# A change to a kernel

A Trainium2 kernel in raw Bass. Each change is traced through the code before it is run; then its result is given, and at the end why.

## The inputs

From the reference program:

~~~python
D_MODEL = 1024
BATCH = 1
SEQ = 128
DEPTH = 1
DEC_BATCH = 1
DEC_SEQ = 256
PAST_LEN = 128
GRID_W = 64
ATTN_HEADS = 8
KV_HEADS = 2
HEAD_DIM = 64
ATTN_WIDTH = ATTN_HEADS * HEAD_DIM
KV_WIDTH = KV_HEADS * HEAD_DIM
ROPE_THETA = 10000.0
Q_BLOCK = 128
GLA_HEADS = 4
GLA_DK = 64
GLA_DV = 128
GLA_K_WIDTH = GLA_HEADS * GLA_DK
GLA_V_WIDTH = GLA_HEADS * GLA_DV
GLA_GATE_RANK = 16
GLA_TAU = 16.0
GLA_CHUNK = 64
N_BRANCHES = 2
IN_WIDTHS = (ATTN_WIDTH, KV_WIDTH, KV_WIDTH, GLA_K_WIDTH, GLA_K_WIDTH, GLA_V_WIDTH, GLA_V_WIDTH,
             2 * GLA_GATE_RANK, N_BRANCHES * D_MODEL)
IN_TOTAL = (ATTN_WIDTH + 2 * KV_WIDTH + 2 * GLA_K_WIDTH + 2 * GLA_V_WIDTH
            + 2 * GLA_GATE_RANK + N_BRANCHES * D_MODEL)
N_GROUPS = 4
EXPERTS_PER_GROUP = 8
N_EXPERTS = N_GROUPS * EXPERTS_PER_GROUP
D_EXPERT = 256
TOP_K_INNER = 2
DEEPNORM_ALPHA = (2.0 * DEPTH) ** 0.25
DEEPNORM_BETA = (8.0 * DEPTH) ** -0.25
LN_EPS = 1e-6
RMS_EPS = 1e-6
~~~

The reference program's inputs, by name, type and shape:

~~~text
x_prompt: float32 [1, 128, 1024]
x_sample: float32 [1, 256, 1024]
cache_k: float32 [1, 1, 128, 2, 64]
cache_v: float32 [1, 1, 128, 2, 64]
state_gla_fwd: float32 [1, 1, 4, 64, 128]
state_gla_bwd: float32 [1, 1, 4, 64, 128]
c: float32 [1, 1024]
c_ctx: float32 [1024]
w_ada: float32 [1, 1024, 6144]
b_ada: float32 [1, 6144]
w_in: float32 [1, 1024, 4384]
q_norm: float32 [1, 64]
k_norm: float32 [1, 64]
gla_w_gate: float32 [1, 2, 16, 256]
gla_b_gate: float32 [1, 2, 256]
gla_norm: float32 [1, 128]
w_br_attn: float32 [1, 512, 1024]
w_br_gla: float32 [1, 512, 1024]
w_out: float32 [1, 1024, 1024]
ln1_g: float32 [1, 1024]
ln1_b: float32 [1, 1024]
router_group_w: float32 [1, 1024, 4]
router_group_b: float32 [1, 4]
router_expert_w: float32 [1, 1024, 32]
router_expert_b: float32 [1, 32]
exp_w_gate: float32 [1, 32, 1024, 256]
exp_w_up: float32 [1, 32, 1024, 256]
exp_w_down: float32 [1, 32, 256, 1024]
ln2_g: float32 [1, 1024]
ln2_b: float32 [1, 1024]
~~~

## The kernel

This version passes the check below. Parts that the changes do not touch are left out, as marked.

~~~python
import numpy as np
from contextlib import ExitStack
import concourse.bass as bass
from concourse import mybir
fp32 = mybir.dt.float32
u32 = mybir.dt.uint32
ALU = mybir.AluOpType
ACT = mybir.ActivationFunctionType
AX = mybir.AxisListType
P = 128
D = 1024
KT = D // P
N_LAT, N_CTX, N_PAST = 256, 128, 128
LAT_TILES, TILES = N_LAT // P, (N_LAT + N_CTX) // P
CTX = TILES - 1
TOKENS = TILES * P
HALF = 512
HEADS, KV, HD = 8, 2, 64
GH, DK, DV = 4, 64, 128
PAIRS = GH // 2
CHUNK = 64
# ... lines 22 to 34 left out
KVL = 2 * KV * HD + 2 * RANK
# ... lines 36 to 40 left out
for _n, _w in CONSTS.items():
# ... lines 42 to 46 left out
def constants():
# ... lines 48 to 60 left out
    rows = np.arange(P)
# ... lines 62 to 77 left out
    for k in range(TOPK):
        for i in range(TILES):
            ids[:, k, i, 0] = k * TOKENS + i * P + rows + 1
            ids[:, k, i, 1] = i * P + rows + 1
    put("ids", ids)
    put("half", rows // SLOT_ROWS - 2.0)
    put("mhalf", np.full((P, 8), -0.5))
    c[:, NCONST:] = 2 * np.arange(TOKENS)[None] + (rows // SLOT_ROWS)[:, None]
    return c
# ... lines 87 to 93 stand in the diff
AFTER[4] += [("z", 0), ("lr", 1), ("kprep", 1)]
AFTER[5] += [("z", 1), ("lr", 2), ("kprep", 2)]
AFTER[6] += [("kT", 0), ("kT", 1), ("z", 2), ("cum", 0)]
AFTER[7] += [("kT", 2), ("kT", 3), ("tr", 0), ("cum", 1)]
AFTER[8] += [("tr", 1), ("at", 0), ("cum", 2)]
AFTER[9] += [("intra", 0), ("tr", 2), ("at", 1)]
AFTER[10] += [("intra", 1), ("at", 2), ("qprep", 0)]
AFTER[11] += [("intra", 2), ("chainL", 0), ("chainC", 0), ("qprep", 1)]
# ... lines 102 to 133 stand in the diff
        self.at = {}
        uses = {b: 0 for b in range(len(banks))}
        for n, job in enumerate(jobs):
            b = n % len(banks)
            self.at[job] = (banks[b], full[b], read[b], uses[b])
            uses[b] += 1
    def bank(self, *job):
        return self.at[job][0]
    def claim(self, pe, *job):
        bank, _, read, k = self.at[job]
        if k:
            pe.wait_ge(read, k)
        return bank
    def filled(self, ins, *job):
        ins.then_inc(self.at[job][1], 1)
    def wait_full(self, eng, *job):
        bank, full, _, k = self.at[job]
        eng.wait_ge(full, k + 1)
        return bank
    def was_read(self, ins, *job):
        ins.then_inc(self.at[job][2], 1)
    def wait_read(self, eng, *job):
        eng.wait_ge(self.at[job][2], self.at[job][3] + 1)
def side_jobs():
    jobs = [("modc", 0), ("xT", 0, 0), ("xT", 0, 1)] + [("xT", i, g) for i in (1, 2) for g in range(2)]
    for kind, a in STEPS:
        if kind == "cum":
            jobs += [("cum", a), ("rest", a), ("decay", a)]
        elif kind == "tr":
            jobs += [("qgT", a), ("kgT", a)]
        elif kind == "at":
            jobs += [("at", a, 0), ("at", a, 1)]
        elif kind == "chainL":
            jobs += [("uL", a, d) for d in range(2) if a < 3]
        elif kind == "chainC":
# ... lines 169 to 175 stand in the diff
def main_jobs():
# ... lines 177 to 183 stand in the diff
    ctx = ExitStack()
    with ctx:
        def sb(name, shape, dt=fp32):
            return ctx.enter_context(nc.sbuf_tensor(name, shape, dt))
        def sem(name):
            return ctx.enter_context(nc.semaphore(name))
        cst = sb("cst", [P, NCONST])
        def const(name, a=0, b=None):
            return cst[:, CAT[name] + a:CAT[name] + (CONSTS[name] if b is None else b)]
# ... lines 193 to 204 left out
        part = PTr
# ... lines 206 to 213 left out
        negmax = sb("negmax", [P, 3])
        rowsum = sb("rowsum", [P, TILES, HEADS])
# ... lines 216 to 219 left out
        Y1 = sb("Y1", [P, TILES, 2, D])
# ... lines 221 to 233 left out
        kvl = carve(TILES, KVL)
        gqk = carve(TILES, 2, GH * DK)
        vg = carve(TILES, HALF)
        rg = carve(TILES, HALF)
# ... lines 238 to 248 left out
        qT = carve(TILES, 4, P)
        kTl = carve(N_LAT + N_PAST)
        kTc = carve(N_CTX)
        kc = carve(KV * HD)
        vc = carve(KV * HD)
        Pr = carve(4, 3 * P)
        early = [X[:, 8544:8544 + KT * HALF], X[:, 0:KT * HALF]]
        wout = [X[:, 10240:10240 + KT * HALF], X[:, 14336:14336 + KT * HALF]]
        hT = Y0
        x = Y2
        y2 = Y2[:, :, :].rearrange("p a b -> p (a b)")
        attnT = y2[:, 0:1536].rearrange("p (i k t) -> p i k t", i=TILES, k=4)
# ... lines 261 to 267 stand in the diff
        mT = Y0
        h2T = Y0
        xr = lambda i: Y2[:, i, :]
        tail = X[:, 18432:24576].rearrange("p (a s d) -> p a s d", a=3, s=2)
        g1b, sc2b, sh2b = tail[:, 0], tail[:, 1], tail[:, 2]
        ln1 = lambda j: Y1[:, j, 0, :]
# ... lines 274 to 340 left out
        mod_d = nc.dram_tensor("modulation_rows", [2, 8 * HALF], fp32).ap()
# ... lines 342 to 345 left out
        main = Banks(banks[0:2], full[0:2], read[0:2], main_jobs())
        side = Banks([banks[i] for i in (2, 3, 7)], [full[i] for i in (2, 3, 7)],
                     [read[i] for i in (2, 3, 7)], side_jobs())
# ... lines 349 to 351 left out
        S = {n: sem(n) for n in (
            "consts_in cond_in params_in states_in zeros_set cond_exp cond_silu x_normed pow_asked "
            "pow_done dve_step small_in kprepped qk_decayed at_masked intra_done gla_full gla_read "
            "negmax_ready q_ready pv_done gout_exp att_ready p_ready gated merged_ready mg_sig ln1_in h2_ready "
            "h2_stored exp_asked exp_done ln2_in both_ready rank_ready zeros_g lexp logg_ready "
            "onehot_ready tables_full idx_ready xTe_full xTe_ready gu_full silu_ready hid_ready hT_full "
# ... lines 358 to 361 left out
        xr_in = [sem(f"xr_in{i}") for i in range(TILES)]
# ... lines 363 to 370 left out
        O = {n: sem(f"over_{n}") for n in (
# ... lines 372 to 383 left out
        def load_part(eng, name, g, e, s, landed):
            src = T[name][0].rearrange("e (h p c) n -> p e h c n", h=2, p=P)
            eng.dma_start(ebuf[s][0][g].rearrange("p (h c) n -> p h c n", h=2), pick(src, e)).then_inc(landed, 16)
# ... lines 387 to 389 left out
        def load_down(eng, e, s, landed):
            if s == PARTED:
                for h in range(2):
                    eng.dma_start(ebuf[s][1][h], T["exp_w_down"][0, e, h * P:(h + 1) * P, :]).then_inc(landed, 16)
                return
            both_halves = whole[s][:, 2 * KD:3 * KD].rearrange("p (h n) -> p h n", h=2)
            src = T["exp_w_down"][0].rearrange("e (h p) n -> p e h n", p=P)
            eng.dma_start(both_halves, pick(src, e)).then_inc(landed, 16)
# ... lines 398 to 404 left out
        def settle(eng):
            eng.sem_inc(S["settled"], 1)
# ... lines 407 to 414 left out
        def _(sp):
            sp.dma_start(cst[:, :], T["consts"][:, 0:NCONST]).then_inc(S["consts_in"], 16)
            def small_loads():
                sp.wait_ge(S["zeros_set"], 3)
                sp.wait_ge(S["zeros_g"], 5)
                for dst, src in ((qnorm, T["q_norm"]), (knorm, T["k_norm"]), (gnorm, T["gla_norm"]),
                                 (zbias, T["gla_b_gate"].rearrange("a j n -> a (j n)"))):
                    sp.dma_start(dst[:, :], src.to_broadcast([P, dst.shape[1]])).then_inc(S["params_in"], 16)
                sp.dma_start(rbias[:, 0:GROUPS], T["router_group_b"].to_broadcast([P, GROUPS])).then_inc(S["params_in"], 16)
# ... lines 424 to 432 left out
                sp.dma_start(kc, T["cache_k"][0, 0].rearrange("t k d -> t (k d)")).then_inc(S["small_in"], 16)
                sp.dma_start(vc, T["cache_v"][0, 0].rearrange("t k d -> t (k d)")).then_inc(S["small_in"], 16)
                for d, src in enumerate((T["state_gla_fwd"], T["state_gla_bwd"])):
                    for hh in range(2):
                        sp.dma_start(Sl[hh * DK:(hh + 1) * DK, d, :, hh * DV:(hh + 1) * DV],
                                      src[0, 0].rearrange("(a b) d e -> b d a e", b=2)[hh]).then_inc(S["states_in"], 16)
            wi = T["w_in"][0].rearrange("(k p) n -> p k n", p=P)
            wa = T["w_ada"][0].rearrange("(p k) n -> p k n", k=KT)
            for j, (kind, n) in enumerate(WEIGHTS):
# ... lines 442 to 447 left out
                elif kind == "kvl":
                    w = buf[:, 0:KT * KVL].rearrange("p (k n) -> p k n", k=KT)
                    sp.dma_start(w[:, :, 0:2 * KV * HD], wi[:, :, OFF[1]:OFF[3]]).then_inc(w_in[j % 2], 16)
                    sp.dma_start(w[:, :, 2 * KV * HD:KVL], wi[:, :, OFF[7]:OFF[8]]).then_inc(w_in[j % 2], 16)
# ... lines 452 to 457 left out
                else:
                    w = buf.rearrange("p (m k n) -> p m k n", m=2, k=4)
                    cols = slice(n * HALF, (n + 1) * HALF)
                    for kv, src in enumerate(T["w_br_attn"][0].rearrange("(a k p) n -> a p k n", a=KV, p=HD)):
                        sp.dma_start(w[kv * HD:(kv + 1) * HD, 0], src[:, :, cols]).then_inc(w_in[j % 2], 16)
                    sp.dma_start(w[:, 1], T["w_br_gla"][0].rearrange("(k p) n -> p k n", p=P)[:, :, cols])\
                        .then_inc(w_in[j % 2], 16)
                if kind == "ada" and n == 0:
                    for i in range(TILES):
                        src = T["x_sample"][0, i * P:(i + 1) * P, :] if i < LAT_TILES else T["x_prompt"][0]
                        sp.dma_start(x[:, i, :], src).then_inc(x_in[i], 16)
# ... lines 469 to 472 left out
            sp.wait_ge(S["att_ready"], TILES)
            side.wait_read(sp, "gT", 1)
# ... lines 475 to 482 left out
            sp.wait_ge(w_free[(len(WEIGHTS) - 1) % 2], (len(WEIGHTS) + 1) // 2)
            sp.wait_ge(w_free[len(WEIGHTS) % 2], len(WEIGHTS) // 2)
# ... lines 485 to 496 left out
            side.wait_full(sp, "hT", TILES - 1, 1)
# ... lines 498 to 517 left out
            sp.dma_start(tokr, T["consts"][:, NCONST:]).then_inc(S["tok_in"], 16)
# ... lines 519 to 524 left out
            for i in range(TILES):
                sp.wait_ge(S["out_ready"], i + 1)
                dst = T["o_sample"][0, i * P:(i + 1) * P, :] if i < LAT_TILES else T["o_prompt"][0]
                sp.dma_start(dst, fin(i, 0)).then_inc(S["out_done"], 16)
            sp.wait_ge(S["out_done"], 16 * TILES)
        @block.gpsimd
        def _(pool):
# ... lines 532 to 579 left out
            def gather_rows(n):
                pool.indirect_dma_start(G[:, n % NSLOT, :], None, h2_d,
                                        bass.IndirectOffsetOnAxis(ap=gidx[:, n:n + 1], axis=0),
                                        bounds_check=2 * TOKENS - 1, oob_is_err=False).then_inc(g_in[n % NSLOT], 16)
# ... lines 584 to 595 left out
            pool.sem_inc(O["turn"], 1)
            def experts(r):
                pool.wait_ge(O["idx_ready"], r)
                settle(pool)
                with pool.Fori(0, NE) as it:
                    done = (r - 1) * NE + it + 1
# ... lines 602 to 605 left out
                    pool.wait_ge(O["gi_set"], done)
                    settle(pool)
                    pool.indirect_dma_start(Go, None, h2_d, bass.IndirectOffsetOnAxis(ap=gi[:, 0:1], axis=0),
                                            bounds_check=2 * TOKENS - 1, oob_is_err=False).then_inc(O["g_in"], 16)
                    pool.wait_ge(O["si_set"], done)
                    settle(pool)
                    pool.wait_ge(O["y_ready"], done)
# ... lines 613 to 616 left out
                    pool.wait_ge(O["scattered"], 16 * done)
                    settle(pool)
                    pool.sem_inc(O["turn"], 1)
                pool.sem_inc(S["round_done"], 1)
            for n in range(NSLOT, SENT + NSLOT + 2):
# ... lines 622 to 625 left out
                if m == CHECK:
                    pool.sem_inc(S["round_done"], 1)
# ... lines 628 to 634 left out
            pool.sem_inc(S["moe_done"], 1)
# ... lines 636 to 638 left out
        def _(dve):
# ... lines 640 to 646 left out
            def tell(ins, name):
                told[name] = told.get(name, 0) + 1
                ins.then_inc(S[name], 1)
                dve.wait_ge(S[name], told[name])
            powers = [0]
            def ask_power(out, in_, scale, shift):
                powers[0] += 1
                V.tensor_scalar(out, in_, scale, shift, ALU.mult, ALU.add).then_inc(S["pow_asked"], 1)
# ... lines 655 to 685 left out
            def rope(src, h, i):
# ... lines 687 to 690 left out
                v = src.rearrange("p (h a b c) -> p h a b c", h=h, a=2, b=2)
                o = t2[:, 0:n].rearrange("p (h a b c) -> p h a b c", h=h, a=2, b=2)
                for b in range(2):
                    step(V.tensor_tensor(o[:, :, :, b, :], v[:, :, :, 1 - b, :],
                                         sn[:, :, b, :].unsqueeze(1).to_broadcast([P, h, 2, w4]), ALU.mult))
                step(V.tensor_tensor(t1[:, 0:n], t1[:, 0:n], t2[:, 0:n], ALU.add))
# ... lines 697 to 704 stand in the diff
            step(V.tensor_scalar_add(conde[:, :, :], conde[:, :, :], 1.0))
            step(V.reciprocal(conde[:, :, :], conde[:, :, :]))
            dve.wait_ge(S["zeros_set"], 3)
            for s in range(2):
                ins = V.tensor_tensor(csil[:, :, s], cond[:, s, :], conde[:, s, :], ALU.mult)
                tell(ins, "cond_silu")
# ... lines 711 to 729 left out
            dve.wait_ge(S["params_in"], 16 * 7)
            def block_rows(hh):
                return slice(hh * DK, (hh + 1) * DK)
            gla_order = {2: 0, 0: 1, 1: 2}
            for kind, a in STEPS:
                if kind == "ada":
# ... lines 736 to 742 stand in the diff
                    ins = rms(k, KV, HD, 1.0 / HD, EPS, knorm[:, :])
                    if a < LAT_TILES:
                        step(ins)
                        rope(k, KV, a)
                        ins = V.tensor_copy(k, t1[:, 0:KV * HD])
                    tell(ins, "kprepped")
                elif kind == "qprep":
                    main.wait_read(dve, "proj", "q", 0, a)
# ... lines 751 to 786 left out
                elif kind in ("chainL", "chainC"):
# ... lines 788 to 793 left out
                    for d in range(2):
# ... lines 795 to 797 left out
                        for pr in range(PAIRS):
                            for hh in range(2):
                                rows, cols = block_rows(hh), slice(hh * DV, (hh + 1) * DV)
# ... lines 801 to 809 left out
                elif kind == "kT":
                    bank = side.wait_full(dve, "kT", a)
                    at_ = (2 if a == 3 else a) * P
                    side.was_read(V.tensor_copy(kTc if a == 2 else kTl[:, at_:at_ + P], bank[:, 0:P]), "kT", a)
# ... lines 814 to 832 left out
                elif kind == "score":
                    i, h = HEAD_JOBS[a]
                    w = 3 * P if i < LAT_TILES else P
                    bank = side.wait_full(dve, "score", a)
                    if a >= 3:
                        side.wait_read(dve, "score", a - 3)
                    V.tensor_reduce(negmax[:, a % 3:a % 3 + 1], bank[:, 0:w], AX.X, ALU.max, negate=True)\
                        .then_inc(S["negmax_ready"], 1)
                    if a % 2 == 1:
                        for n in (a - 1, a):
                            hn = HEAD_JOBS[n][1]
                            side.wait_read(dve, "score", n)
# ... lines 845 to 847 left out
                elif kind == "pT":
                    i, h = HEAD_JOBS[a]
                    w = 3 * P if i < LAT_TILES else P
                    bank = side.wait_full(dve, "pT", a)
                    if a >= 4:
                        dve.wait_ge(S["pv_done"], a // 2 - 1)
                    elif a == 0:
# ... lines 855 to 871 stand in the diff
                    dve.wait_ge(S["mod_in"], 16 * 6)
                    bank = main.wait_full(dve, "wo", n, i)
                    ins = V.tensor_tensor(x1(i)[:, cols], bank[:, :], g1b[:, stream(i), cols], ALU.mult)
                    main.was_read(ins, "wo", n, i)
                    main.wait_read(dve, "wo", n, i)
                    dve.wait_ge(xr_in[i], 16)
# ... lines 878 to 880 left out
                dve.wait_ge(S["ln1_in"], 32)
# ... lines 882 to 929 left out
            def tables(r):
# ... lines 931 to 945 left out
                rows, back, ready = (gidx, sidx, S["idx_ready"]) if isinstance(r, int) else (gidxo, sidxo, O["idx_ready"])
                V.tensor_tensor(rows[:, :], tmpi[:, 1, :], tabs[:, 1, :], ALU.add).then_inc(S["table_step"], 1)
                dve.wait_ge(S["table_step"], 5 * r + 4)
                V.tensor_tensor(back[:, :], tmpi[:, 0, :], tabs[:, 1, :], ALU.add).then_inc(ready, 1)
                V.tensor_scalar(rkj, rkj, -float(SLOT_ROWS), None, ALU.add).then_inc(S["table_step"], 1)
# ... lines 951 to 1034 left out
            for i in range(TILES - 1):
                dve.wait_ge(fin_in[i], 32)
                V.tensor_tensor(fin(i, 0), fin(i, 0), fin(i, 1), ALU.add).then_inc(S["added"], 1)
# ... lines 1038 to 1054 left out
        def _(act):
            A_ = nc.scalar.activation
            act.dma_start(cond[:, 0, :], T["c"][0].rearrange("(p k) -> p k", k=KT)).then_inc(S["cond_in"], 16)
            act.dma_start(cond[:, 1, :], T["c_ctx"].rearrange("(p k) -> p k", k=KT)).then_inc(S["cond_in"], 16)
            act.wait_ge(S["zeros_set"], 3)
            def bias_rows(n):
                act.dma_start(abias[0:2, n % 2, :],
                              T["b_ada"][0:1, n * HALF:(n + 1) * HALF].to_broadcast([2, HALF])).then_inc(b_in[n % 2], 16)
# ... lines 1063 to 1069 left out
            A_(conde[:, :, :], cond[:, :, :], ACT.Exp, scale=-1.0).then_inc(S["cond_exp"], 1)
            for n in (2, 3):
                main.wait_read(act, "ada", n - 2)
                bias_rows(n)
            for n in (4, 5):
                main.wait_read(act, "ada", n - 2)
                bias_rows(n)
            ada_block(4)
            side.wait_read(act, "modc", 0)
            for i in range(TILES):
                bank = side.wait_full(act, "xT", i, 0)
                for k in range(4):
                    ins = A_(hT[:, i, k, :], bank[:, k * P:(k + 1) * P], ACT.Identity,
# ... lines 1083 to 1100 stand in the diff
                    elif what == "z":
                        act.wait_ge(S["z_ready"], a + 1)
                        zz = kl[:, a].rearrange("p d n -> p (d n)")
                        A_(zz, zz, ACT.Exp).then_inc(S["lexp"], 1)
                        act.wait_ge(S["lexp"], 2 * a + 1)
                        A_(zz, zz, ACT.Ln, bias=1.0).then_inc(S["lexp"], 1)
# ... lines 1107 to 1120 left out
                    elif what == "at":
                        if a:
                            act.wait_ge(S["intra_done"], a)
                        for d in range(2):
                            bank = side.wait_full(act, "at", a, d)
                            b4 = bank[:, :].rearrange("p (h t) -> p h t", h=GH)
                            for c in range(2):
                                rows = slice(c * CHUNK, (c + 1) * CHUNK)
                                ins = A_(A[rows, d, :, rows], b4[rows, :, rows], ACT.Copy)
                            side.was_read(ins, "at", a, d)
                    elif what == "qT":
                        bank = side.wait_full(act, "qT", a)
                        side.was_read(A_(qT[:, a].rearrange("p j t -> p (j t)"), bank[:, :], ACT.Copy), "qT", a)
                    elif what == "gout":
                        main.wait_read(act, "proj", "rg", 0, a)
                        act.wait_ge(S["qk_decayed"], TILES)
                        A_(E[:, a].rearrange("p d n -> p (d n)"), rg[:, a, :], ACT.Exp, scale=-1.0)\
                            .then_inc(S["gout_exp"], 1)
# ... lines 1139 to 1172 stand in the diff
            for dst, n in ((g1b, 4), (sc2b, 8), (sh2b, 6)):
                for st in range(2):
                    act.dma_start(dst[:, st, :], mod_d[st:st + 1, (n - 4) * HALF:(n - 2) * HALF].to_broadcast([P, D]))\
                        .then_inc(S["mod_in"], 16)
            for o in range(2):
                for st in range(2):
# ... lines 1179 to 1196 stand in the diff
                    side.was_read(A_(h2T[:, i, 4 * g:4 * g + 4, :].rearrange("p k t -> p (k t)"), bank[:, :], ACT.Copy),
                                  "hT", i, g)
            act.wait_ge(S["h2_ready"], TILES)
            for j in range(2):
                act.dma_start(ln2(j), (T["ln2_g"], T["ln2_b"])[j].to_broadcast([P, D])).then_inc(S["ln2_in"], 16)
            act.wait_ge(S["exp_asked"], 1)
            A_(gtmp[:, :, :], gtmp[:, :, :], ACT.Exp).then_inc(S["exp_done"], 1)
            act.wait_ge(S["exp_asked"], 2)
            A_(rv[:, 3, :], rv[:, 3, :], ACT.Exp).then_inc(S["exp_done"], 1)
            def tokens(b, done):
                A_(xTe[:, b].rearrange("p k n -> p (k n)"), banks[0][:, :], ACT.Copy).then_inc(done, 1)
            def experts(r):
                with act.Fori(0, NE) as it:
# ... lines 1210 to 1212 left out
                    A_(xTo, banks[0][:, :], ACT.Copy).then_inc(O["xTe_ready"], 1)
                    act.wait_ge(O["gu_full"], n + 1)
                    settle(act)
                    A_(sgo, banks[5][:, 0:P], ACT.Silu).then_inc(O["silu_ready"], 1)
            act.wait_ge(S["xTe_full"], 1)
            tokens(0, S["xTe_ready"])
            for n in range(NE):
# ... lines 1220 to 1222 left out
                A_(sg, gub[n % 2][:, 0:P], ACT.Silu).then_inc(S["silu_ready"], 1)
# ... lines 1224 to 1229 left out
        def _(pe):
            mm, tp = nc.tensor.matmul, nc.tensor.transpose
            def weights(*w):
                j = WJ[w]
                pe.wait_ge(w_in[j % 2], WCOUNT[w])
                return W[:, j % 2, :]
            def used(ins, *w):
                ins.then_inc(w_free[WJ[w] % 2], 1)
            def modulation(n):
# ... lines 1239 to 1248 left out
                for k in range(KT):
                    j = k % 4
                    ins = mm(bank[32 * j:32 * j + 32, :], csil[:, k, :], w[:, k, :], start=k < 4, stop=k >= 4,
                             skip_group_check=True)
                main.filled(ins, "ada", n)
                if n < 2:
                    main.wait_full(pe, "ada", n)
                    used(pe.nop(), "ada", n)
            def columns(bank, at, n):
                main.wait_read(pe, "ada", n)
# ... lines 1259 to 1283 left out
            def project(kind, n, i):
                w = weights(kind, n)
                cols = KVL if kind == "kvl" else HALF
                w = w[:, 0:KT * cols].rearrange("p (k n) -> p k n", k=KT)
                if kind == "kvl":
                    for g in range(2):
                        side.wait_read(pe, "xT", i, g)
                bank = main.claim(pe, "proj", kind, n, i)
                for k in range(KT):
                    ins = mm(bank[:, 0:cols], hT[:, i, k, :], w[:, k, :], start=k == 0, stop=k == KT - 1)
                main.filled(ins, "proj", kind, n, i)
# ... lines 1295 to 1300 stand in the diff
                    main.wait_read(pe, "proj", "vg", 0, TILES - 1)
                for d in range(2):
                    for h in range(GH):
                        ins = mm(outb[a][:, h * DV:(h + 1) * DV], A[:, d, h, :], vg[:, a, h * DV:(h + 1) * DV],
                                 start=d == 0 and h == 0, stop=False, skip_group_check=True)
                ins.then_inc(S["intra_done"], 1)
            def chain(lat, a):
# ... lines 1308 to 1317 left out
                if lat or a:
                    for d, (tile, c) in enumerate(where):
                        for pr in range(PAIRS):
                            rows = slice(c * CHUNK, (c + 1) * CHUNK)
# ... lines 1322 to 1327 left out
                for d, (tile, c) in enumerate(where):
                    bank = side.claim(pe, name, a, d)
                    for pr in range(PAIRS):
                        rows = slice(c * CHUNK, (c + 1) * CHUNK)
# ... lines 1332 to 1336 left out
                    side.filled(ins, name, a, d)
            def four(job, src):
                bank = side.claim(pe, *job)
                for j in range(4):
                    ins = tp(bank[:, j * P:(j + 1) * P], src(j), ident)
# ... lines 1342 to 1356 stand in the diff
                        main.wait_read(pe, "proj", "kvl", 0, a)
                        bank = side.claim(pe, "lr", a)
                        side.filled(tp(bank[0:2 * RANK, 0:P], kvl[:, a, 2 * KV * HD:KVL], ident), "lr", a)
                    elif what == "z":
                        side.wait_read(pe, "lr", a)
# ... lines 1362 to 1383 left out
                    elif what == "at":
                        side.wait_read(pe, "qgT", a)
                        side.wait_read(pe, "kgT", a)
                        for d in range(2):
                            bank = side.claim(pe, "at", a, d)
                            for h in range(GH):
                                jj = 2 * d + h // 2
# ... lines 1391 to 1397 left out
                    elif what == "kT":
                        if a < TILES:
                            pe.wait_ge(S["kprepped"], a + 1)
                        bank = side.claim(pe, "kT", a)
                        side.filled(tp(bank[:, 0:P], kvl[:, a, 0:KV * HD] if a < TILES else kc, ident), "kT", a)
                    elif what == "qT":
                        pe.wait_ge(S["q_ready"], a + 1)
                        four(("qT", a), lambda jj: q[:, a, jj * P:(jj + 1) * P])
# ... lines 1406 to 1422 stand in the diff
                        bank = side.claim(pe, "pT", a)
                        for c in range(3 if ti < LAT_TILES else 1):
                            ins = tp(bank[:, c * P:(c + 1) * P], Pr[:, a % 4, c * P:(c + 1) * P], ident)
                        side.filled(ins, "pT", a)
                    elif what == "pv":
                        ti, h = HEAD_JOBS[2 * a]
                        for n in (2 * a, 2 * a + 1):
                            side.wait_read(pe, "pT", n)
                        if h == 0:
                            pe.wait_ge(S["gla_read"], ATT_ORDER[ti])
                        vals = [kvl[:, 0, KV * HD:], kvl[:, 1, KV * HD:], vc] if ti < LAT_TILES else [kvl[:, CTX, KV * HD:]]
                        for c, v in enumerate(vals):
                            for kv in range(KV):
                                rows = slice(kv * HD, (kv + 1) * HD)
                                ins = mm(outb[ti][rows, h * P:(h + 1) * P], v[:, rows],
# ... lines 1438 to 1472 stand in the diff
                pe.wait_ge(S["h2_ready"], i + 1)
                for g in range(2):
                    four(("hT", i, g), lambda jj: xr(i)[:, (4 * g + jj) * P:(4 * g + jj + 1) * P])
            for i in range(TILES):
                second_transposes(i)
                if i == 0:
                    bank = main.claim(pe, "router")
                for g in range(2):
                    side.wait_read(pe, "hT", i, g)
# ... lines 1482 to 1489 left out
            for i in range(1, TILES):
                ins = mm(bank[:, i * NE:TILES * NE], const("ones"), flat[:, 0:(TILES - i) * NE], start=False, stop=True,
                         skip_group_check=True)
# ... lines 1493 to 1508 left out
            def weight_table():
                for j in range(TOPK * TILES):
                    ins = mm(banks[4][:, 2 * NE:3 * NE], Rk[j], idrw[:, j], start=j == 0, stop=j == TOPK * TILES - 1,
                             skip_group_check=True)
                return ins
            def tokens(rows, done):
# ... lines 1515 to 1517 left out
                ins.then_inc(done, 1)
            def gate_up(bank, x_, w, done):
                wg, wu = ebuf[w][0]
                for k in range(KT):
# ... lines 1522 to 1527 left out
                    for a, b, rhs in parts:
                        for hh in range(2):
                            ins = mm(bank[hh * 64:hh * 64 + 64, a:b], x_[:, c, h * 64:h * 64 + 64],
                                     rhs(hh), start=k == 0 and a == 0, stop=k == KT - 1,
                                     skip_group_check=True)
                ins.then_inc(done, 1)
            def down(wd, done, hT_=None):
                hT_ = hidT if hT_ is None else hT_
                for hh in range(2):
                    for o in range(2):
                        ins = mm(banks[6][o * 64:o * 64 + 64, :], hT_[:, hh * 64:hh * 64 + 64],
                                 wd[hh][:, o * HALF:(o + 1) * HALF], start=hh == 0, stop=hh == 1,
                                 skip_group_check=True)
                ins.then_inc(done, 1)
# ... lines 1542 to 1563 left out
            def residual(i, h):
                mm(acc[i][h][:, :], alphaI, x1(i)[:, h * HALF:(h + 1) * HALF], start=True, stop=False,
                   skip_group_check=True)
# ... lines 1567 to 1570 left out
            def experts(r):
# ... lines 1572 to 1577 left out
                with pe.Fori(0, NE) as it:
                    done = (r - 1) * NE + it + 1
                    pe.wait_ge(O["g_in"], 16 * done)
                    settle(pe)
                    tokens(Go, O["xTe_full"])
                    pe.wait_ge(O["w_in"], 32 * done)
                    settle(pe)
                    pe.wait_ge(O["xTe_ready"], done)
                    settle(pe)
                    gate_up(banks[5], xTo.rearrange("p (k n) -> p k n", k=4), OVER, O["gu_full"])
                    pe.wait_ge(O["hid_ready"], done)
                    settle(pe)
                    tp(banks[1][:, 0:P], hido, ident).then_inc(O["hT_full"], 1)
                    pe.wait_ge(O["hT_ready"], done)
                    settle(pe)
                    pe.wait_ge(O["d_in"], 16 * done)
                    settle(pe)
                    down(ebuf[OVER][1], O["y_full"], hidTo)
                    pe.wait_ge(O["y_ready"], done)
# ... lines 1597 to 1605 left out
            for n in range(NE):
                if n == CHECK:
                    overflow(pe, experts)
                    pe.nop().then_inc(S["slots_done"], 1)
# ... lines 1610 to 1631 left out
            for i in range(TILES):
# ... lines 1633 to 1635 left out
                for h in range(2):
                    for k in range(1 if i < TILES - 1 else TOPK):
                        mm(acc[i][h][:, :], ident, fin(i, k)[:, h * HALF:(h + 1) * HALF], start=False, stop=False,
                           skip_group_check=True)
# ... lines 1640 to 1657 left out
    for n, shape in _OUTS:
# ... lines 1659 to 1662 left out
~~~

## The check

Each version is built for the chip and then run in the instruction-level simulator with its race detector on. The run must end, and the outputs must be finite and agree with the reference within bounds. A version can fail by a data race, a semaphore race, a deadlock, NaN or inf, wrong values, a read of memory that it has not written, or a refusal by the build. The simulator fills memory that was never written with NaN and refuses most reads of bytes that still belong to an earlier tile.

## Change 1, to the kernel above

~~~diff
--- before.py
+++ after.py
@@ -87,7 +87,10 @@
 WEIGHTS = ([("ada", n) for n in range(2)]
            + [(x, 0) for x in ("kvl", "gqk", "vg", "q", "rg")] + [("mg", n) for n in range(4)]
            + [("br", n) for n in range(2)])
-PROJ = [(x, n, i) for x, n in WEIGHTS if x in ("kvl", "gqk", "vg", "q", "rg", "mg") for i in range(TILES)]
+MGC = 4
+PROJ = [(x, n, i) for x, n in WEIGHTS if x in ("kvl", "gqk", "vg", "q", "rg") for i in range(TILES)] \
+    + [("mg", n, c) for n in range(4) for c in range(MGC)]
+FIRST_MG = 5 * TILES
 HEAD_JOBS = [(i, h) for i in (2, 0, 1) for j in range(HEADS // KV) for h in (j, j + HEADS // KV)]
 AFTER = {j: [] for j in range(len(PROJ))}
 AFTER[3] += [("lr", 0), ("kprep", 0)]
@@ -102,32 +105,32 @@
 AFTER[12] += [("chainL", 1), ("chainC", 1), ("qprep", 2)]
 AFTER[13] += [("chainL", 2)]
 AFTER[14] += [("chainL", 3), ("qT", 2), ("qT", 0), ("qT", 1), ("gout", 2)]
-AFTER[16] += [("gT", 2)]
-AFTER[17] += [("gout", 0)]
-AFTER[19] += [("gT", 0)]
-AFTER[20] += [("gout", 1)]
-AFTER[22] += [("gT", 1)]
+AFTER[17] += [("gT", 2), ("gout", 0)]
+AFTER[20] += [("gT", 0), ("gout", 1)]
+AFTER[23] += [("gT", 1)]
 LAG = 2
 PAIRED = HEADS // KV
 ATT_ORDER = {2: 1, 0: 2, 1: 3}
 for _m in range(len(HEAD_JOBS) // 2 + LAG):
-    _j = min(15 + _m, len(PROJ) - 1)
+    _j = FIRST_MG + _m
     for _n in (2 * _m - 2, 2 * _m - 1):
         if 0 <= _n < len(HEAD_JOBS):
             AFTER[_j] += [("pT", _n)]
-    for _n in (2 * _m, 2 * _m + 1):
-        if _n < len(HEAD_JOBS):
-            AFTER[_j] += [("score", _n)]
+    AFTER[_j][0:0] = [("score", _n) for _n in (2 * _m, 2 * _m + 1) if _n < len(HEAD_JOBS)]
     if 0 <= _m - LAG:
         AFTER[_j] += [("pv", _m - LAG)]
         if (_m - LAG) % PAIRED == PAIRED - 1:
             AFTER[_j] += [("aout", HEAD_JOBS[2 * (_m - LAG)][0])]
 for _n, _j in zip(range(4, 12), (1, 3, 5, 7, 9, 11, 12, 14)):
-    AFTER[_j + 1].insert(0, ("rows", _n))
     AFTER[_j].insert(0, ("ada", _n))
+AFTER[8].insert(0, ("rows", 0))
+AFTER[15].append(("rows", 1))
 for _j, _i in ((14, 2), (17, 0), (20, 1)):
     AFTER[_j] += [("gout2", _i)]
     AFTER[_j + 1] += [("gout3", _i)]
+SIG_JOB = FIRST_MG + 12
+SIG_BULK = (slice(0, 4), slice(8, 12), slice(4, 8), slice(12, 13))
+SIG_READY = [2] * 4 + [4, 5, 6, 7]
 STEPS = [x for j in range(len(PROJ)) for x in AFTER[j]]
 class Banks:
     def __init__(self, banks, full, read, jobs):
@@ -169,7 +172,6 @@
             jobs += [("uC", a, d) for d in range(2)]
         elif kind in ("lr", "z", "kT", "qT", "gT", "pT", "score", "rows"):
             jobs += [(kind, a)]
-    jobs += [("mT", i, g) for i in range(TILES) for g in range(2)]
     jobs += [("hT", i, g) for i in range(TILES) for g in range(2)]
     jobs += [("rank",), ("count",)]
     return jobs
@@ -177,7 +179,7 @@
     jobs = [("ada", n) for n in range(4)]
     for j, x in enumerate(PROJ):
         jobs += [("proj",) + x] + [step for step in AFTER[j] if step[0] == "ada"]
-    jobs += [("br", n, i, m) for n in range(2) for i in range(TILES) for m in range(2)]
+    jobs += [("br", c, m) for c in range(KT) for m in range(2)]
     jobs += [("wo", n, i) for i in range(TILES) for n in range(2)] + [("router",)]
     return jobs
 def program(nc, T):
@@ -261,7 +263,7 @@
         glaT = y2[:, 1536:3072].rearrange("p (i k t) -> p i k t", i=TILES, k=4)
         t1 = glaT[:, 0, :, :].rearrange("p k t -> p (k t)")
         t2 = glaT[:, 1, :, :].rearrange("p k t -> p (k t)")
-        mgs = Y1
+        mgs = Y1[:, :, :, :].rearrange("p i m n -> p (i m n)").rearrange("p (c t) -> p c t", c=2 * KT)
         adabuf = Y1[:, :, :, :].rearrange("p i m n -> p (i m n)")[:, 0:KT * HALF]
         merged = lambda i: Y1[:, i, 0, :]
         x1 = lambda i: Y1[:, i, 1, :]
@@ -697,8 +699,8 @@
             def modulation(n):
                 bank = main.wait_full(dve, "ada", n)
                 dve.wait_ge(b_in[n % 2], 16 * (n // 2 + 1))
-                if n >= 8:
-                    dve.wait_ge(S["mod_stored"], 16 * (n - 7))
+                if n == 11:
+                    dve.wait_ge(S["mod_stored"], 16 * 4)
                 ins = V.tensor_tensor(part[:, n % 4, :], bank[:, :], abias[:, n % 2, :], ALU.add)
                 main.was_read(ins, "ada", n)
             dve.wait_ge(S["cond_exp"], 1)
@@ -736,7 +738,10 @@
                     modulation(a)
                 elif kind == "rows":
                     bank = side.wait_full(dve, "rows", a)
-                    side.was_read(V.tensor_scalar_add(part[0:2, a % 4, :], bank[0:2, :], float(a // 2 == 4)), "rows", a)
+                    for r in range(4):
+                        rows = slice(32 * r, 32 * r + 2)
+                        ins = V.tensor_scalar_add(part[rows, 3, :], bank[rows, :], float((4 * a + 4 + r) // 2 == 4))
+                    side.was_read(ins, "rows", a)
                 elif kind == "kprep":
                     main.wait_read(dve, "proj", "kvl", 0, a)
                     k = kvl[:, a, 0:KV * HD]
@@ -855,17 +860,16 @@
                         dve.wait_ge(S["mod_stored"], 16 * 8)
                     ins = V.tensor_copy(PTr[:, a % 4, 0:w], bank[:, 0:w])
                     side.was_read(ins, "pT", a)
-            for n in range(2):
-                for i in range(TILES):
-                    gate = [mgs[:, i, m, n * HALF:(n + 1) * HALF] for m in range(2)]
-                    if n == 0:
-                        dve.wait_ge(S["mg_sig"], i + 1)
-                    for m in range(2):
-                        bank = main.wait_full(dve, "br", n, i, m)
-                        ins = V.tensor_tensor(gate[m], bank[:, :], gate[m], ALU.mult)
-                        main.was_read(ins, "br", n, i, m)
-                        main.wait_read(dve, "br", n, i, m)
-                    tell(V.tensor_tensor(gate[0], gate[0], gate[1], ALU.add), "merged_ready")
+            for c in range(KT):
+                dve.wait_ge(S["mg_sig"], SIG_READY[c])
+                for m in range(2):
+                    gate = mgs[:, m * KT + c, :]
+                    bank = main.wait_full(dve, "br", c, m)
+                    ins = V.tensor_tensor(gate, bank[:, 0:TOKENS], gate, ALU.mult)
+                    main.was_read(ins, "br", c, m)
+                    main.wait_read(dve, "br", c, m)
+                by_tile = [mgs[:, m * KT + c, :].rearrange("p (i t) -> p i t", i=TILES) for m in range(2)]
+                tell(V.tensor_tensor(mT[:, :, c, :], by_tile[0], by_tile[1], ALU.add), "merged_ready")
             for i in range(TILES):
                 for n in range(2):
                     cols = slice(n * HALF, (n + 1) * HALF)
@@ -1083,18 +1087,33 @@
                              scale=modc[:, KT + k, stream(i):stream(i) + 1],
                              bias=modc[:, k, stream(i):stream(i) + 1])
                 side.was_read(ins, "xT", i, 0)
-            exps = [0]
-            for j, (kind, n, i) in enumerate(PROJ):
+            def evict_projection(j):
+                kind, n, i = PROJ[j]
                 bank = main.wait_full(act, "proj", kind, n, i)
                 dst = {"kvl": lambda: kvl[:, i, :], "gqk": lambda: gqk[:, i].rearrange("p a b -> p (a b)"),
                        "vg": lambda: vg[:, i, :], "q": lambda: q[:, i, :], "rg": lambda: rg[:, i, :],
-                       "mg": lambda: mgs[:, i, n // 2, (n % 2) * HALF:(n % 2 + 1) * HALF]}[kind]()
-                main.was_read(A_(dst, bank[:, 0:dst.shape[1]], ACT.Copy), "proj", kind, n, i)
+                       "mg": lambda: mgs[:, MGC * n + i, :]}[kind]()
+                ins = A_(dst, bank[:, 0:dst.shape[1]], ACT.Sigmoid if j > SIG_JOB else ACT.Copy)
+                main.was_read(ins, "proj", kind, n, i)
+                if j > SIG_JOB:
+                    main.wait_read(act, "proj", kind, n, i)
+                    act.sem_inc(S["mg_sig"], 1)
+            for j, (kind, n, i) in enumerate(PROJ):
+                if kind != "mg":
+                    evict_projection(j)
                 for what, a in AFTER[j]:
-                    if what == "rows":
-                        main.wait_read(act, "ada", a)
-                        if a + 2 < 12:
-                            bias_rows(a + 2)
+                    if what == "score":
+                        ti, h = HEAD_JOBS[a]
+                        w = 3 * P if ti < LAT_TILES else P
+                        act.wait_ge(S["negmax_ready"], a + 1)
+                        if a >= 4:
+                            side.wait_full(act, "pT", a - 4)
+                        bank = side.bank("score", a)
+                        ins = A_(Pr[:, a % 4, 0:w], bank[:, 0:w], ACT.Exp, bias=negmax[:, a % 3:a % 3 + 1],
+                                 accum_out=rowsum[:, ti, h:h + 1])
+                        side.was_read(ins, "score", a)
+                        if a % 2 == 1:
+                            evict_projection(j)
                     elif what == "lr":
                         bank = side.wait_full(act, "lr", a)
                         side.was_read(A_(lrT[:, a * P:(a + 1) * P], bank[0:2 * RANK, 0:P], ACT.Copy), "lr", a)
@@ -1139,34 +1158,31 @@
                     elif what == "gT":
                         bank = side.wait_full(act, "gT", a)
                         side.was_read(A_(glaT[:, a].rearrange("p k t -> p (k t)"), bank[:, :], ACT.Copy), "gT", a)
-                    elif what == "score":
-                        ti, h = HEAD_JOBS[a]
-                        w = 3 * P if ti < LAT_TILES else P
-                        act.wait_ge(S["negmax_ready"], a + 1)
-                        if a >= 4:
-                            side.wait_full(act, "pT", a - 4)
-                        bank = side.bank("score", a)
-                        ins = A_(Pr[:, a % 4, 0:w], bank[:, 0:w], ACT.Exp, bias=negmax[:, a % 3:a % 3 + 1],
-                                 accum_out=rowsum[:, ti, h:h + 1])
-                        side.was_read(ins, "score", a)
                     elif what == "aout":
                         act.wait_ge(S["pv_done"], PAIRED * ATT_ORDER[a])
                         A_(attnT[:, a].rearrange("p k t -> p (k t)"), outb[a][:, :], ACT.Copy).then_inc(S["att_ready"], 1)
+                if kind == "mg" and not any(what == "score" for what, _ in AFTER[j]):
+                    evict_projection(j)
+                if j == SIG_JOB:
+                    for m in (j - 1, j):
+                        main.wait_read(act, "proj", *PROJ[m])
+                    for done in SIG_BULK:
+                        m = mgs[:, done, :]
+                        A_(m, m, ACT.Sigmoid).then_inc(S["mg_sig"], 1)
                 for what, a in AFTER[j]:
                     if what == "rows":
                         side.wait_read(act, "rows", a)
-                        if a > 4:
-                            act.wait_ge(S["mod_stored"], 16 * (a - 4))
-                        act.dma_start(mod_d[:, (a - 4) * HALF:(a - 3) * HALF], part[0:2, a % 4, :])\
-                            .then_inc(S["mod_stored"], 16)
+                        for r in range(4):
+                            n4 = 4 * a + r
+                            act.dma_start(mod_d[:, n4 * HALF:(n4 + 1) * HALF], part[32 * r:32 * r + 2, 3, :])\
+                                .then_inc(S["mod_stored"], 16)
                     elif what == "ada":
                         main.wait_full(act, "ada", a)
                         if a < 11:
                             ada_block(a + 1)
-            for i in range(TILES):
-                main.wait_read(act, "proj", "mg", 3, i)
-                m = mgs[:, i].rearrange("p m n -> p (m n)")
-                A_(m, m, ACT.Sigmoid).then_inc(S["mg_sig"], 1)
+                        if a + 2 < 12:
+                            main.wait_read(act, "ada", a)
+                            bias_rows(a + 2)
             act.wait_ge(S["pv_done"], len(HEAD_JOBS) // 2)
             act.wait_ge(S["gated"], TILES)
             act.wait_ge(S["mod_stored"], 16 * 8)
@@ -1179,18 +1195,13 @@
                     act.dma_start(g2r[o * SLOT_ROWS:(o + 1) * SLOT_ROWS, st, :],
                                   mod_d[st:st + 1, (6 + o) * HALF:(7 + o) * HALF].to_broadcast([SLOT_ROWS, HALF]))\
                         .then_inc(S["gate2_in"], 16)
-            for i in range(TILES):
-                for g in range(2):
-                    bank = side.wait_full(act, "mT", i, g)
-                    side.was_read(A_(mT[:, i, 4 * g:4 * g + 4, :].rearrange("p k t -> p (k t)"), bank[:, :], ACT.Copy),
-                                  "mT", i, g)
-                if i == 1:
-                    main.wait_full(act, "br", 1, TILES - 1, 1)
-                    for t in range(TILES):
-                        src = T["x_sample"][0, t * P:(t + 1) * P, :] if t < LAT_TILES else T["x_prompt"][0]
-                        act.dma_start(xr(t), src).then_inc(xr_in[t], 16)
-                if i < 2:
-                    act.dma_start(ln1(i), (T["ln1_g"], T["ln1_b"])[i].to_broadcast([P, D])).then_inc(S["ln1_in"], 16)
+            main.wait_full(act, "br", KT - 1, 1)
+            for t in range(TILES):
+                src = T["x_sample"][0, t * P:(t + 1) * P, :] if t < LAT_TILES else T["x_prompt"][0]
+                act.dma_start(xr(t), src).then_inc(xr_in[t], 16)
+            act.wait_ge(S["merged_ready"], KT)
+            for j in range(2):
+                act.dma_start(ln1(j), (T["ln1_g"], T["ln1_b"])[j].to_broadcast([P, D])).then_inc(S["ln1_in"], 16)
             for i in range(TILES):
                 for g in range(2):
                     bank = side.wait_full(act, "hT", i, g)
@@ -1295,6 +1306,29 @@
                 if i == TILES - 1:
                     main.wait_full(pe, "proj", kind, n, i)
                     used(pe.nop(), kind, n)
+            def project_gate(n, c, between):
+                w = weights("mg", n).rearrange("p (k n) -> p k n", k=KT)
+                bank = main.claim(pe, "proj", "mg", n, c)
+                for k in range(KT):
+                    if k == KT // 2:
+                        for a in between:
+                            score(a)
+                    ins = mm(bank[:, 0:TOKENS], w[:, k, c * P:(c + 1) * P], hT[:, :, k, :], start=k == 0, stop=k == KT - 1)
+                main.filled(ins, "proj", "mg", n, c)
+                if c == MGC - 1:
+                    main.wait_full(pe, "proj", "mg", n, c)
+                    used(pe.nop(), "mg", n)
+            def score(a):
+                ti, h = HEAD_JOBS[a]
+                if h == 0:
+                    side.wait_read(pe, "qT", ti)
+                    side.wait_read(pe, "kT", 2)
+                    side.wait_read(pe, "kT", 3)
+                bank = side.claim(pe, "score", a)
+                keys = kTl if ti < LAT_TILES else kTc
+                kv = slice(h // PAIRED * HD, (h // PAIRED + 1) * HD)
+                side.filled(mm(bank[:, 0:keys.shape[1]], qT[kv, ti, h % PAIRED, :], keys[kv, :],
+                               start=True, stop=True), "score", a)
             def intra(a):
                 pe.wait_ge(S["at_masked"], 2 * a + 2)
                 if a == 0:
@@ -1342,15 +1376,20 @@
                 side.filled(ins, *job)
             gla_order = {2: 1, 0: 2, 1: 3}
             for j, (kind, n, i) in enumerate(PROJ):
-                project(kind, n, i)
+                if kind == "mg":
+                    project_gate(n, i, [a for what, a in AFTER[j] if what == "score"])
+                else:
+                    project(kind, n, i)
                 for what, a in AFTER[j]:
                     if what == "ada":
                         modulation(a)
                     elif what == "rows":
                         bank = side.claim(pe, "rows", a)
-                        main.wait_read(pe, "ada", a)
-                        side.filled(mm(bank[0:2, :], const("selcol"), part[:, a % 4, :], start=True, stop=True),
-                                    "rows", a)
+                        for r in range(4):
+                            main.wait_read(pe, "ada", 4 * a + 4 + r)
+                            ins = mm(bank[32 * r:32 * r + 2, :], const("selcol"), part[:, r, :], start=True, stop=True,
+                                     skip_group_check=True)
+                        side.filled(ins, "rows", a)
                     elif what == "lr":
                         if a == 0:
                             pe.wait_ge(S["small_in"], 16 * 5)
@@ -1406,17 +1445,6 @@
                     elif what == "gT":
                         pe.wait_ge(S["gated"], gla_order[a])
                         four(("gT", a), lambda jj: rg[:, a, jj * P:(jj + 1) * P])
-                    elif what == "score":
-                        ti, h = HEAD_JOBS[a]
-                        if h == 0:
-                            side.wait_read(pe, "qT", ti)
-                            side.wait_read(pe, "kT", 2)
-                            side.wait_read(pe, "kT", 3)
-                        bank = side.claim(pe, "score", a)
-                        keys = kTl if ti < LAT_TILES else kTc
-                        kv = slice(h // PAIRED * HD, (h // PAIRED + 1) * HD)
-                        side.filled(mm(bank[:, 0:keys.shape[1]], qT[kv, ti, h % PAIRED, :], keys[kv, :],
-                                       start=True, stop=True), "score", a)
                     elif what == "pT":
                         ti, h = HEAD_JOBS[a]
                         pe.wait_ge(S["p_ready"], a + 1)
@@ -1438,35 +1466,28 @@
                                          PTr[:, (2 * a + kv) % 4, c * P:(c + 1) * P],
                                          start=c == 0, stop=c == len(vals) - 1, skip_group_check=True)
                         ins.then_inc(S["pv_done"], 1)
-            def merged_transposes(i):
-                pe.wait_ge(S["merged_ready"], TILES + i + 1)
-                for g in range(2):
-                    four(("mT", i, g), lambda jj: merged(i)[:, (4 * g + jj) * P:(4 * g + jj + 1) * P])
-            for n in range(2):
-                w = weights("br", n).rearrange("p (m k n) -> p m k n", m=2, k=4)
-                for i in range(TILES):
-                    if n == 0:
-                        pe.wait_ge(S["att_ready"], ATT_ORDER[i])
+            for c in range(KT):
+                w = weights("br", c // 4).rearrange("p (m k n) -> p m k n", m=2, k=4)
+                if c == 0:
+                    pe.wait_ge(S["att_ready"], TILES)
+                    for i in range(TILES):
                         side.wait_read(pe, "gT", i)
-                    for m, src in enumerate((attnT, glaT)):
-                        if n == 1 and i > 0 and m == 1:
-                            merged_transposes(i - 1)
-                        bank = main.claim(pe, "br", n, i, m)
-                        for k in range(4):
-                            ins = mm(bank[:, :], src[:, i, k, :], w[:, m, k, :], start=k == 0, stop=k == 3)
-                        main.filled(ins, "br", n, i, m)
-                main.wait_full(pe, "br", n, TILES - 1, 1)
-                used(pe.nop(), "br", n)
+                for m, src in enumerate((attnT, glaT)):
+                    bank = main.claim(pe, "br", c, m)
+                    for k in range(4):
+                        ins = mm(bank[:, 0:TOKENS], w[:, m, k, (c % 4) * P:(c % 4 + 1) * P], src[:, :, k, :],
+                                 start=k == 0, stop=k == 3)
+                    main.filled(ins, "br", c, m)
+                if c % 4 == 3:
+                    main.wait_full(pe, "br", c, 1)
+                    used(pe.nop(), "br", c // 4)
             for i in range(TILES):
-                if i == 1:
-                    merged_transposes(TILES - 1)
-                for g in range(2):
-                    side.wait_read(pe, "mT", i, g)
                 for n in range(2):
                     pe.wait_ge(wout_in[n], 16)
                     w = wout[n].rearrange("p (k n) -> p k n", k=KT)
                     bank = main.claim(pe, "wo", n, i)
                     for k in range(KT):
+                        pe.wait_ge(S["merged_ready"], k + 1)
                         ins = mm(bank[:, :], mT[:, i, k, :], w[:, k, :], start=k == 0, stop=k == KT - 1)
                     main.filled(ins, "wo", n, i)
             def second_transposes(i):
~~~

### Trace

1. The diff, hunk by hunk.
   - PROJ: mg becomes 4 weights x 4 column chunks. FIRST_MG is added.
   - AFTER: gT moves, scores go to the front, and rows becomes two jobs. SIG_* constants are added.
   - side_jobs loses mT. main_jobs has br(c, m).
   - mgs is re-viewed as 16 x 384.
   - DVE: the mod_stored wait stays only at n == 11. rows handles four quadrants. The merge is written into mT.
   - ACT: evictions sit inside the score steps, sigmoids are bulk or fused, the rows stores and bias_rows move, and the xr and ln1 loads move.
   - PE: project_gate with scores in the middle, grouped rows, transposed br, and wo with per-k waits.

2. Job numbers. PROJ has 15 + 16 = 31 entries, 0..30. HEAD_JOBS has 24, so `_m` runs 0..13 and `_j` 15..28. Scores fall in 15..26, pT in 16..27, pv in 17..28. AFTER[15] = score 0, score 1, rows 1, gout3 2. AFTER[17] = score 4, 5, gT 2, gout 0, pT 2, 3, pv 0, gout2 0. All keys exist.

3. Does PE claim side banks in STEPS order? The scores lead each AFTER list, and project_gate issues them before the rest, so yes. The side sequence is qT 2, 0, 1, s0, s1, rows1, s2, s3, pT0, pT1, s4, s5, gT2, pT2, pT3. With three banks, s4 takes s3's bank (ACT reads it in iteration 16). s5 takes pT0's, which DVE reads in step 16 after `mod_stored` 128; ACT issues the last four of those stores in iteration 15. In a middle trip the even score follows the previous odd score (the gT, where the previous trip has one), and the odd one follows a pT of the previous step. That pT waits for a pv two trips back. No cycle.

4. Main banks. proj 15 takes proj 14's bank and proj 16 takes ada 11's, which DVE frees. proj 17 needs proj 15's eviction, done by ACT at score 1 (`if a % 2 == 1: evict_projection(j)`). ACT reaches it after negmax 2, which needs only the scores issued at k == 4 of project_gate(15). PE then finishes the group unaided. For j = 27..30 no score exists, so the later `evict_projection(j)` line runs. Each mg job is evicted exactly once.

5. Can the score matmul inside an open group spoil the partial sum? Its start flag clears bits only in its own bank. The Trainium skill's PSUM page limits the zero region to the bank and quadrants written. Side banks are 2, 3, 7 and main banks 0, 1. Separate.

6. Gate layout. Y1 holds 3*2*1024 = 6144 = 16*384. The eviction index `MGC * n + i` is branch n//2, feature chunk (n%2)*4 + i, which equals `m * KT + c`. lhsT is [128,128] and rhs hT[:, :, k, :] is [128,3,128]; the output is 384 fp32 = 1536 bytes, inside a bank.
   adabuf covers the first 4096 elements of Y1. ada 11 is issued in AFTER[14] ahead of proj 15, and PE matmuls complete in program order, so `wait_full` of proj 15 closes that overlap.

7. Sigmoids. At j = 27 ACT waits for reads of proj 26 and 27, one in each main bank, so all 13 copies have landed. The bulk increments 1..4 cover columns 0-3, 8-11, 4-7, 12. Jobs 28, 29, 30 write columns 13, 14, 15 and bring 5, 6, 7, each after waiting for its own activation. c = 0..3 needs c and 8+c: count 2. c = 4 needs 4 and 12: count 4. c = 5, 6, 7 need counts 5, 6, 7. SIG_READY matches. All increments come from ACT in order, so no wait is met by another one.

8. mT is Y0, also hT. Might DVE overwrite hT while proj 30 reads it, given that mg_sig 2 comes at job 27? DVE first executes `main.wait_full(dve, "br", c, m)`; br(0,0) is issued after proj 30 on PE, and in-order completion settles it.

9. Modulation rows. rows 0 reads part slots 0..3, holding n = 4..7, behind `wait_read` of each. DVE waits for rows 0 full, then writes slot 3, partitions 32r..32r+1. n = 8, 9, 10 reuse slots 0..2, whose only reader is finished. n = 11 waits 64, the four stores of rows 0; stores of rows 1 cannot have begun, since they follow n = 11. The +1 applies at n = 8, 9. Columns n4 = 4a + r fill 0..7. pT 0 waits 128 before overwriting PTr. Matmul outputs start at 0/32/64/96, legal column tiles in different quadrants.

10. Bias rows. `bias_rows(a + 2)` now follows `wait_read` of ada a. n = 4, 5 were loaded earlier, and the loop supplies 6..11. DVE has ada first in its AFTER list, so ACT does not wait on anything behind itself.

11. gT 2 moves to 17, gT 0 to 20, gT 1 to 23. gout3 for these tiles is at 15, 18, 21, so gated counts 1, 2, 3 come first. gT 0 writes the bytes of t1; the last rope is in step 11 and the last qprep in step 12. The bodies of gout2 and gout3 are left out.

12. br. The attnT write for tile 1 comes at j = 28; PE waits `att_ready` 3 and the three gT reads before c = 0. Weight slices `(c % 4) * P` of br c//4 give feature chunk c. br 0 is released at c == 3, br 1 at c == 7, each after `wait_full`. DVE waits for both products before the add, and one PSUM operand is used. mT[:, i, c, :] holds features on partitions, the form wo reads.

13. wo. Matmul k waits merged_ready k + 1, up to 8 = KT. x1(i) overlaps the gates in Y1, but `tell` makes DVE wait for its last merge. ln1 loads wait merged_ready 8. xr loads overwrite attnT/glaT after `wait_full` of br(7,1), the last PE reader. h2T in Y0 is written after hT-job transposes issued behind all wo matmuls.

14. Bank rotation afterwards. Side jobs drop by 6 rows and 6 mT = 12, a multiple of 3. Main jobs grow by 4 + 4 = 8, even. Router, rank and count stay in the same physical banks, so the fixed-bank uses that follow meet the same tenants. `exps` is removed; the printed z lines do not use it. SP's left-out waits are not judged.

15. Weighing. No printed line leaves an access unordered or a count unreachable. The riskiest new access is DVE's write into mT over hT while late gate projections could still read; the `wait_full` of br(0, 0) closes it. Next is the reuse of part slot 3, closed by the 64 wait. The forecast is a pass, with residual risk in left-out lines.

Verdict before the run: it passes the check (chance of passing: 82 in 100).

### Result

The version passed the check. It also gave the right result on a Trainium2 chip.

## Why change 1 passed

A near version failed with a data race:

~~~text
RaceCondition: Single-core race (core 0)
READ(Y1) without proper synchronization with prior op WRITE(Y1) which is Activation instruction #141, but this READ is only synchronized with Activation instructions through #139.
Prior Instruction I-2525 : ACT Activation wait:S[bank0_full]>=20 out=[dt.float32@Y1_set+4224:[[6144, 128], [1, 384]]] in=[dt.float32@bank0_set:[[512, 128], [1, 384]], 0, 1, 0] func=ActivationFunctionType.Copy  update:S[bank0_read]++1
Current Instruction I-2529 : ACT Activation out=[dt.float32@Y1_set+3072:[[6144, 128], [1, 1536]]] in=[dt.float32@Y1_set+3072:[[6144, 128], [1, 1536]], 0, 1, 0] func=ActivationFunctionType.Sigmoid  update:S[mg_sig]++1
~~~

From that version to this one:

~~~diff
--- before.py
+++ after.py
@@ -1165,4 +1165,6 @@
                     evict_projection(j)
                 if j == SIG_JOB:
+                    for m in (j - 1, j):
+                        main.wait_read(act, "proj", *PROJ[m])
                     for done in SIG_BULK:
                         m = mgs[:, done, :]
~~~

The easiest break was the bulk Sigmoid at `SIG_JOB = FIRST_MG + 12` = 27. ACT reads back from `mgs` the columns that its own copies have just written.

Job 26 is `("mg", 2, 3)`. Its copy goes to column `MGC * n + i` = 11, at element 11·384 = 4224. Job 27 writes column 12. The second bulk slice, `slice(8, 12)`, starts at 8·384 = 3072 and covers 1536 elements, so it includes column 11.

The near version lacked only `for m in (j - 1, j): main.wait_read(act, "proj", *PROJ[m])`. Its message names this pair: the copy to `Y1_set+4224` out of bank0, and the Sigmoid reading `Y1_set+3072`, with ACT synchronised through #139 and not #141. The `slice(12, 13)` Sigmoid depends in the same way on job 27's copy (not run as a separate failure).

No ada job lies between proj 26 and proj 27, so they use the two different main banks. Waiting for both reads therefore covers every earlier copy.

The deciding rule comes from the message: issue order on one engine does not count as synchronisation for a read of just-written bytes. The Trainium skill's VectorE page agrees in kind, with measured stale same-engine reads, one of them of a ScalarE accumulator output.

The trace in hindsight. Step 7 decided it: it named the waits on proj 26 and 27 and the 13 copies they cover, which is what the near version lacked. Step 15 ranked another access as riskiest.

Step 3's "That pT waits for a pv two trips back" holds when counted from the trip of the odd score that takes the pT's bank. The wait is `a // 2 - 1`, so pT 4 at job 18 needs pv 0 at job 17, one trip before the pT and two before score 9 at job 19. The order has no cycle.

Step 9's 128 wait for pT 0, step 11's claim on the last rope and step 14's later fixed-bank uses rest partly on left-out lines. The pass settles these for the simulator, and the chip run gave the right result.

To carry over. When an engine's bulk in-place operation reads what its own recent instructions wrote, map each slice to the last writer of every column and check that a completion wait or an explicit drain covers it.
